# A change to a kernel

A Trainium2 kernel in Tile. Each change is traced through the code before it is run; then its result is given, and at the end why.

## The inputs

From the reference program:

~~~python
D_MODEL = 1024
BATCH = 1
SEQ = 1024
DEPTH = 1
DEC_BATCH = 1
DEC_SEQ = 32
PAST_LEN = 512
CHUNK = 64
N_PREV_CHUNKS = 8
BAND_PAST = N_PREV_CHUNKS * CHUNK
BAND = BAND_PAST + CHUNK
HEAD_DIM = 64
D_MIX = D_MODEL
D_A = D_MIX // 2
D_B = D_MIX - D_A
N_HEADS_A = D_A // HEAD_DIM
N_HEADS_B = D_B // HEAD_DIM
REL_CLIP = 128
SB_BLOCK = 128
D_PLE = 256
RMS_EPS = 1e-6
D_IN = 4 * D_A + 4 * D_B
ATTN_SCALE = HEAD_DIM ** -0.5
NEG_INF = -1e30
SPLIT_IDX = [int(v) for v in np.cumsum([D_A] * 4 + [D_B] * 4)[:-1]]
kernel_name = "hybrid_band_stickbreaking_stream_step"
_drawn_inputs = setup_inputs
def setup_inputs(seed: int = 0) -> dict:
    key = jax.random.key(seed)
    ks = jax.random.split(key, 16)
    f32 = jnp.float32
    la = min(BAND_PAST, PAST_LEN)
    nrm = lambda k, shape: jax.random.normal(k, shape, f32)
    return {
        "x_prompt": nrm(ks[0], (BATCH, SEQ, D_MODEL)),
        "x_sample": nrm(ks[1], (DEC_BATCH, DEC_SEQ, D_MODEL)),
        "p_prompt": nrm(ks[2], (DEPTH, BATCH, SEQ, D_PLE)),
        "p_sample": nrm(ks[3], (DEPTH, DEC_BATCH, DEC_SEQ, D_PLE)),
        "cache_a_k": nrm(ks[4], (DEPTH, DEC_BATCH, la, N_HEADS_A, HEAD_DIM)),
        "cache_a_v": nrm(ks[5], (DEPTH, DEC_BATCH, la, N_HEADS_A, HEAD_DIM)),
        "cache_b_k": nrm(ks[6], (DEPTH, DEC_BATCH, PAST_LEN, N_HEADS_B, HEAD_DIM)),
        "cache_b_v": nrm(ks[7], (DEPTH, DEC_BATCH, PAST_LEN, N_HEADS_B, HEAD_DIM)),
        "g_pre": 1.0 + 0.05 * nrm(ks[8], (DEPTH, D_MODEL)),
        "w_in": nrm(ks[9], (DEPTH, D_MODEL, D_IN)) * D_MODEL ** -0.5,
        "rel_bias": 0.1 * nrm(ks[10], (DEPTH, N_HEADS_A, 2 * REL_CLIP + 1)),
        "w_out": nrm(ks[11], (DEPTH, D_MIX, D_MODEL)) * D_MIX ** -0.5,
        "g_post": 1.0 + 0.05 * nrm(ks[12], (DEPTH, D_MODEL)),
        "w_ple": nrm(ks[13], (DEPTH, D_PLE, D_MODEL)) * D_PLE ** -0.5,
        "w_ple_gate": nrm(ks[14], (DEPTH, D_MODEL, D_MODEL)) * D_MODEL ** -0.5,
    }
def setup_inputs(seed=0):
    import zlib
    import numpy as np
    out = dict(_drawn_inputs(seed))
    spreads = {}
    factors = {'rel_bias': 6.319}
    for name, (base, spread) in spreads.items():
        noise = np.random.default_rng([zlib.crc32(name.encode()), seed]).standard_normal(out[name].shape)
        drawn = base * np.exp(spread * noise) if base else spread * noise
        out[name] = __import__('jax').numpy.asarray(drawn.astype(out[name].dtype))
    for name, factor in factors.items():
        out[name] = (out[name] * factor).astype(out[name].dtype)
    return out
~~~

## The kernel

This version passes the check below. Parts that the changes do not touch are left out, as marked.

~~~python
from contextlib import ExitStack
import concourse.bass as bass
import concourse.tile as tile
from concourse import mybir
from concourse.masks import make_identity
from concourse._compat import with_exitstack
F32 = mybir.dt.float32
F32R = mybir.dt.float32r
AF = mybir.ActivationFunctionType
ALU = mybir.AluOpType
P = 128
D = 1024
SEQ = 1024
NS = 32
T = SEQ + NS
CH = 352
NCH = 3
KD = 8
PAST = 512
HD = 64
NEG = -1e30
EPS = 1e-6
SCALE = HD ** -0.5
NT = 9
def f(ap):
    return ap.bitcast(F32)
# ... lines 27 to 33 left out
):
    nc = tc.nc
    dma = nc.sync.dma_start
    const = ctx.enter_context(tc.tile_pool(name="const", bufs=1))
    dram = ctx.enter_context(tc.tile_pool(name="scratch", bufs=1, space=bass.MemoryType.DRAM))
    ps = ctx.enter_context(tc.tile_pool(name="ps", bufs=1, space=bass.MemoryType.PSUM))
    PS_BUFS = {"mm": 2, "S": 3, "T": 2, "PV": 1}
    def psum(tag, name):
        return ps.tile([P, 512], F32, tag=tag, name=name, bufs=PS_BUFS[tag])
    o_dr = [dram.tile([8, P, 2 * P], F32, tag=f"o_dr{g}", name=f"o_dr{g}") for g in range(4)]
    os_dr = dram.tile([8, P, NS], F32, tag="os_dr", name="os_dr")
    g_dr = dram.tile([8, P, T], F32, tag="g_dr", name="g_dr")
    r_dr = dram.tile([8, 768], F32, tag="r_dr", name="r_dr")
    ple_dr = dram.tile([T, D], F32, tag="ple_dr", name="ple_dr")
    small = ctx.enter_context(tc.tile_pool(name="small", bufs=1))
    wpool = ctx.enter_context(tc.tile_pool(name="wpool", bufs=1, side="right"))
    top = ExitStack()
    hnp = top.enter_context(tc.tile_pool(name="hnp", bufs=1, side="right"))
    hnh = [hnp.tile([P, KD, CH], F32R, tag=f"hnh{c}", name=f"hnh{c}") for c in range(NCH)]
    hnl = [hnp.tile([P, KD, CH], F32R, tag=f"hnl{c}", name=f"hnl{c}") for c in range(NCH)]
    at2 = top.enter_context(tc.tile_pool(name="at2", bufs=1, side="right"))
    at_stack = ExitStack()
    ident = const.tile([P, P], F32, tag="ident", name="ident")
    make_identity(nc, ident)
    halfp = const.tile([P, 1], F32, tag="halfp", name="halfp")
    nc.gpsimd.memset(halfp, -0.5)
    maskb = const.tile([P, P], F32, tag="maskb", name="maskb")
    nc.gpsimd.memset(maskb, 0.0)
    nc.gpsimd.affine_select(
        out=maskb, in_=maskb, pattern=[[-1, P]], base=0, channel_multiplier=1,
        compare_op=ALU.is_gt, fill=NEG,
    )
    masks = const.tile([P, NS], F32, tag="masks", name="masks")
    for h in range(4):
        dma(masks[h * NS:(h + 1) * NS, :], maskb[0:NS, 0:NS])
    qsS = const.tile([P, 4, NS], F32, tag="qsS", name="qsS")
    ksS = const.tile([P, 4, NS], F32, tag="ksS", name="ksS")
    vsT = const.tile([NS, 4, P], F32, tag="vsT", name="vsT")
    at = at_stack.enter_context(tc.tile_pool(name="at", bufs=1))
    def rstd_of(ms, name, n):
        r = small.tile([P, 1], F32, tag="rstd", name=name, bufs=4)
        nc.gpsimd.tensor_scalar(r[0:n], ms[0:n], EPS, None, ALU.add)
        nc.gpsimd.tensor_tensor(r[0:n], r[0:n], halfp[0:n], ALU.pow)
        return r
    NAMES = ["qA", "kA", "vA", "gA", "qB", "kB", "vB", "gB"]
    def load_w(kind, p):
        c0 = NAMES.index(kind) * 512 + p * P
        out = []
        for kh in range(2):
            n = f"{kind}{p}_{kh}"
            raw = wpool.tile([P, 4, P], F32, tag="wr", name="wr_" + n, bufs=4)
            dma(raw, w_in[0, kh * 512:(kh + 1) * 512, c0:c0 + P].rearrange("(k p) c -> p k c", p=P))
            hi = wpool.tile([P, 4, P], F32R, tag="wh", name="wh_" + n, bufs=4)
            lo = wpool.tile([P, 4, P], F32R, tag="wl", name="wl_" + n, bufs=4)
            nc.vector.tensor_copy(hi, raw)
            nc.gpsimd.tensor_tensor(lo, raw, f(hi), ALU.subtract)
            out.append((hi, lo))
        return out
    def load_x(t):
        n = min(P, T - t * P)
        xt = at.tile([P, D], F32, tag="om", name=f"x{t}", bufs=3)
        dma(xt[0:n], x_prompt[0, t * P:t * P + n, :] if t < 8 else x_sample[0])
        return xt, n
    def norm_tile(t, xt, n, gp):
        sq = at.tile([P, D], F32, tag="be", name=f"sq{t}", bufs=3)
        ms = small.tile([P, 1], F32, tag="ms", name=f"ms{t}", bufs=4)
        nc.scalar.activation(sq[0:n], xt[0:n], AF.Square, scale=1.0 / 32.0, accum_out=ms[0:n])
        r = rstd_of(ms, f"rs{t}", n)
        nc.vector.scalar_tensor_tensor(sq[0:n], xt[0:n], r[0:n], gp[0:n], ALU.mult, ALU.mult)
        for kh in range(2):
            pt = psum("T", f"ptx{t}_{kh}")
            for k in range(4):
                nc.tensor.transpose(pt[:, k * P:k * P + n], sq[0:n, (kh * 4 + k) * P:(kh * 4 + k + 1) * P], ident[0:n, 0:n])
            src = pt.rearrange("p (k t) -> p k t", k=4)
            lo_t, end = t * P, t * P + n
            a = lo_t
            while a < end:
                c = a // CH
                b = min(end, (c + 1) * CH)
                dst = (slice(None), slice(kh * 4, kh * 4 + 4), slice(a - c * CH, b - c * CH))
                sv = src[:, :, a - lo_t:b - lo_t]
                nc.scalar.copy(hnh[c][dst], sv)
                nc.vector.tensor_tensor(hnl[c][dst], sv, f(hnh[c][dst]), ALU.subtract)
                a = b
    def bias_rows():
        rb = at.tile([8, 257], F32, tag="om", name="rb", bufs=3)
        dma(rb, rel_bias[0])
        R = at.tile([8, 768], F32, tag="be", name="R", bufs=3)
        nc.gpsimd.memset(R, 0.0)
        nc.vector.tensor_scalar(R[:, 256:768], R[:, 256:768], rb[:, 0:1], None, ALU.add)
        nc.vector.tensor_copy(R[:, 0:256], rb[:, 0:256][:, ::-1])
        dma(r_dr, R)
    def bias_src(h, rows, first, cols):
        base = r_dr[h:h + 1, 640 - first - cols:641 - first]
        return bass.AP(tensor=base.tensor, offset=base.offset, ap=[[1, rows], [1, cols]])
    KDh, KLD, Lq, V2 = {}, {}, {}, {}
    def halves(h):
        return slice(h * HD, (h + 1) * HD), slice((1 - h) * HD, (2 - h) * HD)
    def prep_k(nm, h, st):
        r, o = halves(h)
        kd = at.tile([P, SEQ], F32R, tag=f"kd{h}", name=f"kd{nm}{h}")
        kl = at.tile([P, SEQ], F32R, tag=f"kl{h}", name=f"kl{nm}{h}")
        nc.vector.tensor_copy(kd[r], st[r, 0:SEQ])
        nc.vector.tensor_tensor(kl[r], st[r, 0:SEQ], f(kd[r]), ALU.subtract)
        dma(f(kd[o]), f(kd[r]))
        dma(f(kl[o]), f(kl[r]))
        KDh[h], KLD[h] = kd, kl
    def prep_q(nm, h, st):
        r, o = halves(h)
        L = at.tile([P, SEQ], F32R, tag=f"L{h}", name=f"L{nm}{h}")
        nc.vector.tensor_copy(L[r], st[r, 0:SEQ])
        nc.vector.tensor_tensor(L[o], st[r, 0:SEQ], f(L[r]), ALU.subtract)
        Lq[h] = L
    def prep_v(nm, h, tok):
        r, o = halves(h)
        v2 = at.tile([P, 8, P], F32R, tag=f"v2{h}", name=f"v2{nm}{h}")
        nc.vector.tensor_copy(v2[:, :, r], tok[:, 0:8, r])
        nc.vector.tensor_tensor(v2[:, :, o], tok[:, 0:8, r], f(v2[:, :, r]), ALU.subtract)
        V2[h] = v2
    def sidx(ab, p):
        return (0 if ab == "A" else 4) + p
    def token_major(ab, p, src, nm, b0):
        out = at2.tile([P, NT, P], F32, tag="tok", name=f"{nm}t{ab}{p}", bufs=2)
        for g0 in range(b0, 8, 4):
            pt = psum("T", f"pt{nm}{ab}{p}_{g0}")
            for b in range(4):
                nc.tensor.transpose(pt[:, b * P:(b + 1) * P], src[:, (g0 + b) * P:(g0 + b + 1) * P], ident)
            nc.scalar.copy(out[:, g0:g0 + 4, :], pt.rearrange("p (b c) -> p b c", b=4))
        pt = psum("T", f"pt{nm}{ab}{p}_s")
        nc.tensor.transpose(pt[0:NS, 0:P], src[:, SEQ:T], ident)
        nc.scalar.copy(out[0:NS, 8, :], pt[0:NS, 0:P])
        return out
    def cache_out(ab, p, tok, o_p, o_s):
        b0 = 4 if ab == "A" else 0
        h2 = slice(2 * p, 2 * p + 2)
        dma(o_p[0, 0, :, h2, :].rearrange("(b p) h d -> p b (h d)", p=P), tok[:, b0:8, :])
        dma(o_s[0, 0, :, h2, :].rearrange("p h d -> p (h d)"), tok[0:NS, 8, :])
    src_of = {}
    def col_steps(j):
# ... lines 173 to 175 left out
        box = {}
        steps = []
        def mms(c, part):
            if part == 0:
                if c == 0:
                    ensure(j)
                    ensure(j + 1)
                    if k != "g":
                        box["st"] = at2.tile([P, T], F32, tag="stg", name=f"st{kind}{p}", bufs=3)
# ... lines 185 to 194 left out
            if k == "g":
                sg = at2.tile([P, CH], F32, tag="sg", name=f"sg{kind}{p}_{c}", bufs=2)
# ... lines 197 to 206 left out
        def after_q():
            src_of["q", ab, p] = box["st"]
            nc.gpsimd.tensor_scalar(qsS[:, n % 4, :], box["st"][:, SEQ:T], 1.0, 1.0, ALU.mult, ALU.mult)
        def after_k():
            src_of["k", ab, p] = box["st"]
            nc.gpsimd.tensor_scalar(ksS[:, n % 4, :], box["st"][:, SEQ:T], 1.0, 1.0, ALU.mult, ALU.mult)
        def out_k():
            tok = token_major(ab, p, box["st"], "k", 4 if ab == "A" else 0)
            cache_out(ab, p, tok, *((ak_p, ak_s) if ab == "A" else (bk_p, bk_s)))
        def after_v():
            tok = token_major(ab, p, box["st"], "v", 0)
            src_of["v", ab, p] = tok
            nc.gpsimd.tensor_scalar(vsT[:, n % 4, :], tok[0:NS, 8, :], 1.0, 1.0, ALU.mult, ALU.mult)
            cache_out(ab, p, tok, *((av_p, av_s) if ab == "A" else (bv_p, bv_s)))
        if k == "q":
            steps.append((0.0, after_q))
        elif k == "k":
            steps.append((0.0, after_k))
            steps.append((1.0, out_k))
        elif k == "v":
            steps.append((1.0, after_v))
        return steps
    def attention(ab, p, h):
        nm = f"{ab}{p}{h}"
        state = {}
        box = {}
        def begin():
            if ab == "A":
                bias = at2.tile([P, 640], F32, tag="bias", name=f"bias{nm}", bufs=2)
                dma(bias, bias_src(2 * p + h, P, 0, 640))
                nc.gpsimd.memset(bias[0:HD, 0:HD], NEG)
                nc.gpsimd.memset(bias[HD:P, 576:640], NEG)
                box["bias"] = bias
        def lo_block(i):
            return max(0, i - 4) if ab == "A" else 0
        def scores(i):
            L, kd, kl = Lq[h], KDh[h], KLD[h]
            b0 = lo_block(i)
            n = (i + 1 - b0) * P
            k0 = b0 * P
            cut = [0, 320, 640] if n == 640 else list(range(0, n, 512)) + [n]
            w0 = at.tile([P, SEQ + 1], F32, tag="om", name=f"om{nm}_{i}", bufs=3)
            w1 = at.tile([P, SEQ], F32, tag="be", name=f"be{nm}_{i}", bufs=3)
            pieces = []
            for j in range(len(cut) - 1):
                s = psum("S", f"S{nm}_{i}_{j}")[:, 0:cut[j + 1] - cut[j]]
                lhs = L[:, i * P:(i + 1) * P]
                ks = slice(k0 + cut[j], k0 + cut[j + 1])
                nc.tensor.matmul(s, lhs, kd[:, ks], start=True, stop=False)
                nc.tensor.matmul(s, lhs, kl[:, ks], start=False, stop=True)
                pieces.append((cut[j], cut[j + 1], s))
            if ab == "B":
                a, b, s = pieces[-1]
                dg = s[:, b - a - P:b - a]
                nc.vector.tensor_tensor(dg, dg, maskb, ALU.add)
                nc.gpsimd.memset(w0[:, n:n + 1], 1.0)
                for a, b, s in pieces:
                    nc.scalar.activation(w0[:, a:b], s, AF.Sigmoid, scale=-1.0)
                for a, b, s in pieces:
                    nc.scalar.activation(w1[:, a:b], s, AF.Sigmoid)
                rev = w0[:, 1:n + 1][:, ::-1]
                nc.vector.tensor_tensor_scan(rev, rev, rev, 1.0, ALU.mult, ALU.bypass)
                nc.gpsimd.tensor_tensor(w1[:, 0:n], w1[:, 0:n], w0[:, 1:n + 1], ALU.mult)
            else:
                m = small.tile([P, 4], F32, tag="stat", name=f"stat{nm}_{i}", bufs=6)
                for j, (a, b, s) in enumerate(pieces):
                    nc.vector.tensor_tensor_reduce(
                        w0[:, a:b], s, box["bias"][:, n - b:n - a][:, ::-1], 1.0,
                        -3e38 if j == 0 else m[:, j - 1:j], ALU.add, ALU.max, m[:, j:j + 1])
                last = len(pieces) - 1
                nc.vector.tensor_scalar(m[:, 2:3], m[:, last:last + 1], -1.0, None, ALU.mult)
                nc.scalar.activation(w1[:, 0:n], w0[:, 0:n], AF.Exp, bias=m[:, 2:3], accum_out=m[:, 3:4])
                nc.vector.reciprocal(m[:, 3:4], m[:, 3:4])
                nc.gpsimd.tensor_scalar(w1[:, 0:n], w1[:, 0:n], m[:, 3:4], 1.0, ALU.mult, ALU.mult)
            state[i] = w1
        wT = {}
        def weights_t(i):
            g, q = i // 2, (i % 2) * P
            gb = lo_block(2 * g)
            if i % 2 == 0:
                ng = 2 * g + 2 - gb
                wT[g] = [
                    (at.tile([P, 4, 2 * P], F32R, tag="wTh", name=f"wTh{nm}_{g}_{j}", bufs=4),
                     at.tile([P, 4, 2 * P], F32R, tag="wTl", name=f"wTl{nm}_{g}_{j}", bufs=4))
                    for j in range((ng + 3) // 4)
                ]
            b0 = lo_block(i)
            w1 = state.pop(i)
            b = b0
            while b <= i:
                j = (b - gb) // 4
                e = min(i + 1, gb + 4 * (j + 1))
                m = e - b
                pt = psum("T", f"ptw{nm}_{i}_{j}")
                for x in range(m):
                    nc.tensor.transpose(pt[:, x * P:(x + 1) * P], w1[:, (b - b0 + x) * P:(b - b0 + x + 1) * P], ident)
                hi, lo = wT[g][j]
                o = b - gb - 4 * j
                src = pt[:, 0:m * P].rearrange("p (b c) -> p b c", b=m)
                nc.scalar.copy(hi[:, o:o + m, q:q + P], src)
                nc.vector.tensor_tensor(lo[:, o:o + m, q:q + P], src, f(hi[:, o:o + m, q:q + P]), ALU.subtract)
                b = e
        def values(g):
            v2 = V2[h]
            gb = lo_block(2 * g)
            acc = psum("PV", f"PV{nm}_{g}")[:, 0:2 * P]
            order = [2 * g] + [b for b in range(gb, 2 * g + 2) if b != 2 * g]
            n = 0
# ... lines 315 to 324 left out
            ot = at.tile([P, 2 * P], F32, tag="ot", name=f"ot{nm}_{g}", bufs=3)
# ... lines 326 to 328 left out
        def cost(i):
            return i + 1 - lo_block(i)
# ... lines 331 to 337 left out
    def sample_attention(ab, gi):
        nm = f"s{ab}{gi}"
# ... lines 340 to 343 left out
        NK = PAST + NS
        bx = {}
        def load():
            Kc = at.tile([P, 4, 256], F32, tag="be", name="Kc" + nm, bufs=3)
            dma(Kc, ck[0, 0, :, h4, :].rearrange("(b p) h d -> p b (h d)", p=P))
            if ab == "A":
                bias = at2.tile([P, NK], F32, tag="bias", name="bias" + nm, bufs=2)
                for h in range(4):
                    dma(bias[h * NS:(h + 1) * NS, :], bias_src(4 * gi + h, NS, 0, NK))
                bx["bias"] = bias
            bx["Kc"] = Kc
        def queries():
            Qf = at.tile([P, 2, P], F32, tag="ot", name="Qf" + nm, bufs=3)
            Qh = at.tile([P, 2, P], F32R, tag="ot", name="Qh" + nm, bufs=3)
            Ql = at.tile([P, 2, P], F32R, tag="ot", name="Ql" + nm, bufs=3)
# ... lines 359 to 365 left out
            Kh = at.tile([P, 2, PAST], F32R, tag="wTh", name="Kh" + nm, bufs=4)
            Kl = at.tile([P, 2, PAST], F32R, tag="wTl", name="Kl" + nm, bufs=4)
            Knh = small.tile([P, 2, NS], F32R, tag="Knh", name="Knh" + nm)
            Knl = small.tile([P, 2, NS], F32R, tag="Knl", name="Knl" + nm)
# ... lines 370 to 379 left out
        def scores():
# ... lines 381 to 390 left out
            w0 = at.tile([P, SEQ + 1], F32, tag="om", name="w0" + nm, bufs=3)
            w1 = at.tile([P, SEQ], F32, tag="be", name="w1" + nm, bufs=3)
# ... lines 393 to 403 left out
            else:
                m = small.tile([P, 4], F32, tag="stat", name="stat" + nm, bufs=6)
# ... lines 406 to 414 left out
            Vc = at.tile([P, 4, 256], F32, tag="be", name="Vc" + nm, bufs=3)
            dma(Vc, cv[0, 0, :, h4, :].rearrange("(b p) h d -> p b (h d)", p=P))
            bx["Vc"] = Vc
        def weights():
            w1 = bx["w1"]
            wh = at.tile([P, 5, P], F32R, tag="wTh", name="wh" + nm, bufs=4)
            wl = at.tile([P, 5, P], F32R, tag="wTl", name="wl" + nm, bufs=4)
# ... lines 422 to 431 left out
            Vh = at.tile([P, 4, 256], F32R, tag="wTh", name="Vh" + nm, bufs=4)
            Vl = at.tile([P, 4, 256], F32R, tag="wTl", name="Vl" + nm, bufs=4)
            Vnh = small.tile([NS, 256], F32R, tag="Vnh", name="Vnh" + nm)
            Vnl = small.tile([NS, 256], F32R, tag="Vnl", name="Vnl" + nm)
# ... lines 436 to 441 left out
        def values():
# ... lines 443 to 447 left out
                        nc.tensor.matmul(acc, bx[w][:, b, :], bx["V" + v][:, b, :], start=(n == 0), stop=False)
# ... lines 449 to 451 left out
            Dg = small.tile([NS, 256], F32, tag="sD", name="D" + nm)
# ... lines 453 to 456 left out
        def out():
            pt = psum("T", f"pto{nm}")
            for a in range(2):
                nc.tensor.transpose(pt[:, a * NS:(a + 1) * NS], bx["Dg"][:, a * P:(a + 1) * P], ident[0:NS, 0:NS])
            Os = small.tile([P, 2, NS], F32, tag="sO", name="O" + nm)
            nc.vector.tensor_copy(Os, pt[:, 0:2 * NS].rearrange("p (a q) -> p a q", a=2))
            for a in range(2):
                dma(os_dr[s0 + a], Os[:, a, :])
        return [(0.0, load), (0.9, queries), (2.0, scores), (0.5, weights), (1.6, values), (0.2, out)]
    def load_square(src, k, hi, lo, nm, cols):
        raw = wpool.tile([P, 512], F32, tag="wr", name=f"{nm}r{k}_{cols.start}", bufs=4)
        dma(raw, src[0, k * P:(k + 1) * P, cols])
        nc.vector.tensor_copy(hi, raw)
        eng = nc.gpsimd if k % 2 else nc.vector
        eng.tensor_tensor(lo, raw, f(hi), ALU.subtract)
    HALF = [slice(0, 512), slice(512, 1024)]
    def rows_of(t):
        return t * P, min(P, T - t * P)
    def ple_steps(fa):
        W = {}
        def weights():
            for k in range(2):
                for q in range(2):
                    hi = wpool.tile([P, 512], F32R, tag="wh", name=f"wph{k}{q}", bufs=4)
                    lo = wpool.tile([P, 512], F32R, tag="wl", name=f"wpl{k}{q}", bufs=4)
                    load_square(w_ple, k, hi, lo, "wp", HALF[q])
                    W[k, q] = (hi, lo)
        box = {}
        def inputs(t):
            t0, n = rows_of(t)
            pp = fa.tile([P, 256], F32, tag="pp", name=f"pp{t}")
            dma(pp[0:n], p_prompt[0, 0, t0:t0 + n, :] if t < 8 else p_sample[0, 0])
            pt = psum("T", f"ptp{t}")
            for k in range(2):
                nc.tensor.transpose(pt[:, k * P:k * P + n], pp[0:n, k * P:(k + 1) * P], ident[0:n, 0:n])
            src = pt[:, 0:256].rearrange("p (k t) -> p k t", k=2)[:, :, 0:n]
            ph = fa.tile([P, 2, P], F32R, tag="ph", name=f"ph{t}")
            pl = fa.tile([P, 2, P], F32R, tag="pl", name=f"pl{t}")
            nc.scalar.copy(ph[:, :, 0:n], src)
            nc.vector.tensor_tensor(pl[:, :, 0:n], src, f(ph[:, :, 0:n]), ALU.subtract)
            out = fa.tile([P, D], F32, tag="h1", name=f"ple{t}", bufs=2)
            box[t] = (ph, pl, out)
        def product(t, q):
            t0, n = rows_of(t)
            ph, pl, out = box[t]
            acc = psum("mm", f"ple{t}_{q}")[0:n]
            i = 0
            for k in range(2):
                hi, lo = W[k, q]
                for a, b in ((ph, hi), (ph, lo), (pl, hi)):
                    nc.tensor.matmul(acc, a[:, k, 0:n], b, start=(i == 0), stop=(i == 5))
                    i += 1
            nc.scalar.copy(out[0:n, HALF[q]], acc)
            if q == 1:
                dma(ple_dr[t0:t0 + n, :], out[0:n])
        steps = [(0.0, weights)]
        for t in range(NT):
            steps.append((0.2, lambda t=t: inputs(t)))
            for q in range(2):
                steps.append((1.3, lambda t=t, q=q: product(t, q)))
        return steps
# ... lines 518 to 522 left out
    for n in range(-1, 7):
        a = len(order)
        ab, p = pairs[n + 1]
        order += [(k + ab, p) for k in "kqv"]
        for _ in range(share.get(n, 0)):
            order.append(gates.pop(0))
        span.append((a, len(order)))
    loaded = {}
    def ensure(j):
        if j < len(order) and j not in loaded:
            loaded[j] = load_w(*order[j])
    done = set()
    prep = {}
    for n, (ab, p) in enumerate(pairs):
        for h in range(2):
            for k, fn in (("k", prep_k), ("q", prep_q), ("v", prep_v)):
                prep[n, h, k] = lambda ab=ab, p=p, h=h, k=k, fn=fn: fn(f"{ab}{p}", h, src_of[k, ab, p])
    def prepare():
        for key in list(prep):
            n, h, k = key
            before = ("V", n - 1, h, 3) if k == "v" else ("S", n - 1, h, 7)
            if (k, *pairs[n]) in src_of and (n == 0 or before in done):
                prep.pop(key)()
    def attention_stream():
        units = [(n, h, i) for n in range(8) for h in range(2) for i in range(8)]
        heads = {(n, h): attention(*pairs[n], h) for n in range(8) for h in range(2)}
        seq = {n: [] for n in range(8)}
        def put(n, key, at_n):
            m, h = key[0], key[1]
            t, fn = heads[m, h][key[2:]]
            name = (key[2], m, h, key[3] if len(key) > 3 else 0)
            def run():
                fn()
                done.add(name)
            need = None
            if key[2] == "S" and key[3] == 0:
                need = [(m, h, "k"), (m, h, "q")]
            if key[2] == "V" and key[3] == 0:
                need = [(m, h, "v")]
            seq[at_n].append((t, run, need))
        for u in range(len(units) + 3):
            at_n = units[min(u, len(units) - 1)][0]
            if u >= 2:
                at_n = units[min(u - 2, len(units) - 1)][0]
            if u < len(units):
                n, h, i = units[u]
                if i == 0:
                    put(n, (n, h, "B"), at_n)
                put(n, (n, h, "S", i), at_n)
            if 2 <= u < len(units) + 2:
                n, h, i = units[u - 2]
                put(n, (n, h, "T", i), at_n)
            if 3 <= u:
                n, h, i = units[u - 3]
                if i % 2 == 1:
                    put(n, (n, h, "V", i // 2), at_n)
        return seq
    def weave(att, den):
        ta = sum(x[0] for x in att) or 1.0
        td = sum(x[0] for x in den) or 1.0
        ia = idn = 0
        pa = pd = 0.0
        while ia < len(att) or idn < len(den):
            take_a = ia < len(att) and (idn >= len(den) or pa / ta <= pd / td)
            if take_a and att[ia][2] and any(x in prep for x in att[ia][2]):
                assert idn < len(den)
                take_a = False
            if take_a:
                att[ia][1]()
                pa += att[ia][0]
                ia += 1
            else:
                den[idn][1]()
                pd += den[idn][0]
                idn += 1
            prepare()
    def with_sample(att, steps):
        out = list(att)
        gap = max(1, (len(att) - 6) // len(steps))
        for x, st in reversed(list(enumerate(steps))):
            out.insert(4 + x * gap, (st[0], st[1], None))
        return out
    GPRE = at.tile([P, D], F32, tag="wTl", name="gpre", bufs=4)
    xs = {}
    for t in range(3):
        xs[t] = load_x(t)
        if t == 0:
            dma(GPRE, g_pre[0:1, :].to_broadcast([P, D]))
    ensure(0)
    for t in range(3):
# ... lines 613 to 615 left out
    for c in range(NCH):
# ... lines 617 to 619 left out
        for j in range(2):
            for st in first[j][4 * c:4 * c + 4]:
                st[1]()
    bias_rows()
    for j in range(2):
        for st in first[j][12:]:
            st[1]()
            prepare()
    for st in first[2]:
        st[1]()
        prepare()
    seq = attention_stream()
    for n in range(7):
        den = []
        for j in range(*span[n + 1]):
            den += col_steps(j)
        att = seq[n]
        if n % 2 == 1:
            att = with_sample(att, sample_attention(pairs[n][0], pairs[n][1] // 2))
        weave(att, den)
    top.close()
    fa = ctx.enter_context(tc.tile_pool(name="fa", bufs=1, side="right"))
    woh = fa.tile([P, KD, D], F32R, tag="woh", name="woh")
    wol = fa.tile([P, KD, D], F32R, tag="wol", name="wol")
    GP = fa.tile([P, D], F32, tag="GP", name="GP")
    def load_wo():
        for k in range(KD):
            for q in range(2):
                load_square(w_out, k, woh[:, k, HALF[q]], wol[:, k, HALF[q]], "wo", HALF[q])
    den = ple_steps(fa)
    den[3:3] = [(0.0, load_wo), (0.0, lambda: dma(GP, g_post[0:1, :].to_broadcast([P, D])))]
    weave(with_sample(seq[7], sample_attention("B", 1)), den)
    at_stack.close()
    fb = ctx.enter_context(tc.tile_pool(name="fb", bufs=1))
    wgh = fb.tile([P, KD, D], F32R, tag="wgh", name="wgh")
    wgl = fb.tile([P, KD, D], F32R, tag="wgl", name="wgl")
    def out_load(t):
        t0, n = rows_of(t)
        oT = fa.tile([P, KD, P], F32, tag="oT", name=f"oT{t}", bufs=2)
        gT = fa.tile([P, KD, P], F32, tag="gT", name=f"gT{t}", bufs=1)
        osrc = o_dr[t // 2][:, :, t % 2 * P:t % 2 * P + P] if t < 8 else os_dr
        dma(oT[:, :, 0:n], osrc.rearrange("k p t -> p k t"))
        dma(gT[:, :, 0:n], g_dr[:, :, t0:t0 + n].rearrange("k p t -> p k t"))
        xt = fa.tile([P, D], F32, tag="x2", name=f"x2_{t}", bufs=2)
        dma(xt[0:n], x_prompt[0, t0:t0 + n, :] if t < 8 else x_sample[0])
        nc.gpsimd.tensor_tensor(oT[:, :, 0:n], oT[:, :, 0:n], gT[:, :, 0:n], ALU.mult)
        oh, ol = [], []
        for q in range(2):
            hi = wpool.tile([P, 4, P], F32R, tag="wh", name=f"oh{t}_{q}", bufs=4)
            lo = wpool.tile([P, 4, P], F32R, tag="wl", name=f"ol{t}_{q}", bufs=4)
            src = oT[:, q * 4:q * 4 + 4, 0:n]
            nc.vector.tensor_copy(hi[:, :, 0:n], src)
            nc.vector.tensor_tensor(lo[:, :, 0:n], src, f(hi[:, :, 0:n]), ALU.subtract)
            oh.append(hi)
            ol.append(lo)
        return xt, oh, ol
    def out_proj(t, xt, oh, ol):
        t0, n = rows_of(t)
        ys = []
        ms = small.tile([P, 2], F32, tag="ms2", name=f"ms2_{t}", bufs=2)
        h1 = fa.tile([P, D], F32, tag="h1", name=f"h1_{t}", bufs=2)
        for q in range(2):
            y = psum("mm", f"y{t}_{q}")[0:n]
            i = 0
            for k in range(KD):
                for a, b in ((oh, woh), (oh, wol), (ol, woh)):
                    nc.tensor.matmul(y, a[k // 4][:, k % 4, 0:n], b[:, k, HALF[q]], start=(i == 0), stop=(i == 23))
                    i += 1
            nc.scalar.activation(h1[0:n, HALF[q]], y, AF.Square, scale=1.0 / 32.0, accum_out=ms[0:n, q:q + 1])
            ys.append(y)
        nc.gpsimd.tensor_tensor(ms[0:n, 0:1], ms[0:n, 0:1], ms[0:n, 1:2], ALU.add)
        r = rstd_of(ms[:, 0:1], f"r2_{t}", n)
        for q in range(2):
            nc.vector.scalar_tensor_tensor(h1[0:n, HALF[q]], ys[q], r[0:n], GP[0:n, HALF[q]], ALU.mult, ALU.mult)
            nc.gpsimd.tensor_tensor(h1[0:n, HALF[q]], h1[0:n, HALF[q]], xt[0:n, HALF[q]], ALU.add)
        return h1
    def gate_out(t, h1):
        t0, n = rows_of(t)
        hh = fb.tile([P, KD, P], F32R, tag="hh", name=f"hh{t}")
        hl = fb.tile([P, KD, P], F32R, tag="hl", name=f"hl{t}")
        for q in range(2):
            pt = psum("T", f"pth{t}_{q}")
            for k in range(4):
                nc.tensor.transpose(pt[:, k * P:k * P + n], h1[0:n, (q * 4 + k) * P:(q * 4 + k + 1) * P], ident[0:n, 0:n])
            src = pt.rearrange("p (k t) -> p k t", k=4)[:, :, 0:n]
            ks = slice(q * 4, q * 4 + 4)
            nc.scalar.copy(hh[:, ks, 0:n], src)
            nc.vector.tensor_tensor(hl[:, ks, 0:n], src, f(hh[:, ks, 0:n]), ALU.subtract)
        ot = fb.tile([P, D], F32, tag="o2", name=f"o2_{t}", bufs=2)
        pl = fb.tile([P, D], F32, tag="pl2", name=f"pl2_{t}", bufs=1)
        dma(pl[0:n], ple_dr[t0:t0 + n, :])
        for q in range(2):
            gt = psum("S", f"gt{t}_{q}")[0:n]
            i = 0
            for k in range(KD):
                for a, b in ((hh, wgh), (hh, wgl), (hl, wgh)):
                    nc.tensor.matmul(gt, a[:, k, 0:n], b[:, k, HALF[q]], start=(i == 0), stop=(i == 23))
                    i += 1
            nc.scalar.activation(ot[0:n, HALF[q]], gt, AF.Sigmoid)
            nc.vector.tensor_tensor(ot[0:n, HALF[q]], ot[0:n, HALF[q]], pl[0:n, HALF[q]], ALU.mult)
            nc.gpsimd.tensor_tensor(ot[0:n, HALF[q]], ot[0:n, HALF[q]], h1[0:n, HALF[q]], ALU.add)
        dma(y_p[0, t0:t0 + n, :] if t < 8 else y_s[0], ot[0:n])
    tiles = [0, 1, 2, 3, 8, 4, 5, 6, 7]
    nxt = out_load(tiles[0])
    for k in range(KD):
        for q in range(2):
            load_square(w_gate, k, wgh[:, k, HALF[q]], wgl[:, k, HALF[q]], "wg", HALF[q])
    prev = None
    for x, t in enumerate(tiles):
        cur = nxt
        if x + 1 < NT:
            nxt = out_load(tiles[x + 1])
        h1 = out_proj(t, *cur)
        if prev is not None:
            gate_out(*prev)
        prev = (t, h1)
    gate_out(*prev)
_INS = [
    "x_prompt", "x_sample", "p_prompt", "p_sample",
    "cache_a_k", "cache_a_v", "cache_b_k", "cache_b_v",
    "g_pre", "w_in", "rel_bias", "w_out", "g_post", "w_ple", "w_ple_gate",
]
_OUTS = [
# ... lines 743 to 748 left out
def kernel(**inputs):
# ... lines 750 to 752 left out
    from concourse.bass_utils import run_bass_kernel_spmd as _run
    nc = _bacc.Bacc("TRN2", target_bir_lowering=False, num_devices=1, dynamic_dma_scratch_size=1024)
    arrays, args = {}, []
    for name in _INS:
        a = _np.ascontiguousarray(inputs[name])
        arrays[f"in_{name}_dram"] = a
        args.append(nc.dram_tensor(f"in_{name}_dram", a.shape, mybir.dt.from_np(a.dtype), kind="ExternalInput").ap())
    for i, shape in enumerate(_OUTS):
        args.append(nc.dram_tensor(f"out_{i}_dram", shape, F32, kind="ExternalOutput").ap())
    with _tile.TileContext(nc) as tc:
        stream_step(tc, *args)
    r = _run(nc, [arrays], core_ids=[0])
    return tuple(r.results[0][f"out_{i}_dram"] for i in range(len(_OUTS)))
~~~

## The check

Each version is built for the chip and then run in the instruction-level simulator with its race detector on. The run must end, and the outputs must be finite and agree with the reference within bounds. A version can fail by a data race, a semaphore race, a deadlock, NaN or inf, wrong values, a read of memory that it has not written, or a refusal by the build. The simulator fills memory that was never written with NaN and refuses most reads of bytes that still belong to an earlier tile. Tile gives a tile its slot at its first write; tiles of one tag take their slots in the order in which the code first writes them, while other ready work may be reordered; a deadlock over slots is found when the kernel is built.

## Change 1, to the kernel above

~~~diff
--- before.py
+++ after.py
@@ -69,7 +69,9 @@
     qsS = const.tile([P, 4, NS], F32, tag="qsS", name="qsS")
     ksS = const.tile([P, 4, NS], F32, tag="ksS", name="ksS")
     vsT = const.tile([NS, 4, P], F32, tag="vsT", name="vsT")
+    at0 = ctx.enter_context(tc.tile_pool(name="at0", bufs=1))
     at = at_stack.enter_context(tc.tile_pool(name="at", bufs=1))
+    opnd = [at0, at]
     def rstd_of(ms, name, n):
         r = small.tile([P, 1], F32, tag="rstd", name=name, bufs=4)
         nc.gpsimd.tensor_scalar(r[0:n], ms[0:n], EPS, None, ALU.add)
@@ -131,8 +133,8 @@
         return slice(h * HD, (h + 1) * HD), slice((1 - h) * HD, (2 - h) * HD)
     def prep_k(nm, h, st):
         r, o = halves(h)
-        kd = at.tile([P, SEQ], F32R, tag=f"kd{h}", name=f"kd{nm}{h}")
-        kl = at.tile([P, SEQ], F32R, tag=f"kl{h}", name=f"kl{nm}{h}")
+        kd = opnd[h].tile([P, SEQ], F32R, tag=f"kd{h}", name=f"kd{nm}{h}")
+        kl = opnd[h].tile([P, SEQ], F32R, tag=f"kl{h}", name=f"kl{nm}{h}")
         nc.vector.tensor_copy(kd[r], st[r, 0:SEQ])
         nc.vector.tensor_tensor(kl[r], st[r, 0:SEQ], f(kd[r]), ALU.subtract)
         dma(f(kd[o]), f(kd[r]))
@@ -140,13 +142,13 @@
         KDh[h], KLD[h] = kd, kl
     def prep_q(nm, h, st):
         r, o = halves(h)
-        L = at.tile([P, SEQ], F32R, tag=f"L{h}", name=f"L{nm}{h}")
+        L = opnd[h].tile([P, SEQ], F32R, tag=f"L{h}", name=f"L{nm}{h}")
         nc.vector.tensor_copy(L[r], st[r, 0:SEQ])
         nc.vector.tensor_tensor(L[o], st[r, 0:SEQ], f(L[r]), ALU.subtract)
         Lq[h] = L
     def prep_v(nm, h, tok):
         r, o = halves(h)
-        v2 = at.tile([P, 8, P], F32R, tag=f"v2{h}", name=f"v2{nm}{h}")
+        v2 = opnd[h].tile([P, 8, P], F32R, tag=f"v2{h}", name=f"v2{nm}{h}")
         nc.vector.tensor_copy(v2[:, :, r], tok[:, 0:8, r])
         nc.vector.tensor_tensor(v2[:, :, o], tok[:, 0:8, r], f(v2[:, :, r]), ALU.subtract)
         V2[h] = v2
@@ -244,7 +246,7 @@
             b0 = lo_block(i)
             n = (i + 1 - b0) * P
             k0 = b0 * P
-            cut = [0, 320, 640] if n == 640 else list(range(0, n, 512)) + [n]
+            cut = [0, n] if n <= 512 else [0, n // 2, n]
             w0 = at.tile([P, SEQ + 1], F32, tag="om", name=f"om{nm}_{i}", bufs=3)
             w1 = at.tile([P, SEQ], F32, tag="be", name=f"be{nm}_{i}", bufs=3)
             pieces = []
@@ -283,7 +285,7 @@
         def weights_t(i):
             g, q = i // 2, (i % 2) * P
             gb = lo_block(2 * g)
-            if i % 2 == 0:
+            if g not in wT:
                 ng = 2 * g + 2 - gb
                 wT[g] = [
                     (at.tile([P, 4, 2 * P], F32R, tag="wTh", name=f"wTh{nm}_{g}_{j}", bufs=4),
@@ -544,7 +546,9 @@
             if (k, *pairs[n]) in src_of and (n == 0 or before in done):
                 prep.pop(key)()
     def attention_stream():
-        units = [(n, h, i) for n in range(8) for h in range(2) for i in range(8)]
+        units = [(n, h, i) for n in range(8) for h in range(2)
+                 for i in (range(7, -1, -1) if (n, h) == (7, 1) else range(8))]
+        first_i = {(n, h): 7 if (n, h) == (7, 1) else 0 for n in range(8) for h in range(2)}
         heads = {(n, h): attention(*pairs[n], h) for n in range(8) for h in range(2)}
         seq = {n: [] for n in range(8)}
         def put(n, key, at_n):
@@ -555,9 +559,9 @@
                 fn()
                 done.add(name)
             need = None
-            if key[2] == "S" and key[3] == 0:
+            if key[2] == "S" and key[3] == first_i[m, h]:
                 need = [(m, h, "k"), (m, h, "q")]
-            if key[2] == "V" and key[3] == 0:
+            if key[2] == "V" and key[3] == first_i[m, h] // 2:
                 need = [(m, h, "v")]
             seq[at_n].append((t, run, need))
         for u in range(len(units) + 3):
@@ -566,7 +570,7 @@
                 at_n = units[min(u - 2, len(units) - 1)][0]
             if u < len(units):
                 n, h, i = units[u]
-                if i == 0:
+                if i == first_i[n, h]:
                     put(n, (n, h, "B"), at_n)
                 put(n, (n, h, "S", i), at_n)
             if 2 <= u < len(units) + 2:
@@ -574,7 +578,7 @@
                 put(n, (n, h, "T", i), at_n)
             if 3 <= u:
                 n, h, i = units[u - 3]
-                if i % 2 == 1:
+                if i % 2 != first_i[n, h] % 2:
                     put(n, (n, h, "V", i // 2), at_n)
         return seq
     def weave(att, den):
@@ -596,11 +600,11 @@
                 pd += den[idn][0]
                 idn += 1
             prepare()
+    SAMPLE_AT = [1, 11, 16, 24, 30, 35]
     def with_sample(att, steps):
         out = list(att)
-        gap = max(1, (len(att) - 6) // len(steps))
-        for x, st in reversed(list(enumerate(steps))):
-            out.insert(4 + x * gap, (st[0], st[1], None))
+        for at_, st in reversed(list(zip(SAMPLE_AT, steps))):
+            out.insert(at_, (st[0], st[1], None))
         return out
     GPRE = at.tile([P, D], F32, tag="wTl", name="gpre", bufs=4)
     xs = {}
@@ -647,93 +651,122 @@
             for q in range(2):
                 load_square(w_out, k, woh[:, k, HALF[q]], wol[:, k, HALF[q]], "wo", HALF[q])
     den = ple_steps(fa)
-    den[3:3] = [(0.0, load_wo), (0.0, lambda: dma(GP, g_post[0:1, :].to_broadcast([P, D])))]
+    den[1:1] = [(8.0, lambda: None)]
+    den[5:5] = [(0.0, load_wo), (0.0, lambda: dma(GP, g_post[0:1, :].to_broadcast([P, D])))]
     weave(with_sample(seq[7], sample_attention("B", 1)), den)
     at_stack.close()
     fb = ctx.enter_context(tc.tile_pool(name="fb", bufs=1))
     wgh = fb.tile([P, KD, D], F32R, tag="wgh", name="wgh")
     wgl = fb.tile([P, KD, D], F32R, tag="wgl", name="wgl")
+    TILES = [7, 6, 5, 8, 4, 3, 2, 1, 0]
+    par = {t: x % 2 for x, t in enumerate(TILES)}
+    def put_parts(hl, q, src, n):
+        up = hl[0][q][:, :, 0:n]
+        dn = hl[0][q][:, :, n:2 * n] if n < P else hl[1][q][:, :, 0:n]
+        nc.scalar.copy(up, src)
+        nc.vector.tensor_tensor(dn, src, f(up), ALU.subtract)
+    def product(acc_tag, name, hl, W, n, cols):
+        wh, wl = W
+        if n == P:
+            acc = psum(acc_tag, name)[:, 0:cols.stop - cols.start]
+            ops = ((hl[0], wh), (hl[0], wl), (hl[1], wh))
+            m = P
+        else:
+            acc = psum(acc_tag, name)[0:2 * n, 0:cols.stop - cols.start]
+            ops = ((hl[0], wh), (hl[0], wl))
+            m = 2 * n
+        i, last = 0, KD * len(ops) - 1
+        for k in range(KD):
+            for a, b in ops:
+                nc.tensor.matmul(acc, a[k // 4][:, k % 4, 0:m], b[:, k, cols], start=(i == 0), stop=(i == last))
+                i += 1
+        return acc
+    def joined(acc, pool, name, n):
+        if n == P:
+            return acc
+        y = pool.tile([P, 512], F32, tag="join", name=name, bufs=2)
+        nc.scalar.copy(y[0:n], acc[n:2 * n])
+        nc.vector.tensor_tensor(y[0:n], acc[0:n], y[0:n], ALU.add)
+        return y[0:n]
     def out_load(t):
         t0, n = rows_of(t)
         oT = fa.tile([P, KD, P], F32, tag="oT", name=f"oT{t}", bufs=2)
-        gT = fa.tile([P, KD, P], F32, tag="gT", name=f"gT{t}", bufs=1)
         osrc = o_dr[t // 2][:, :, t % 2 * P:t % 2 * P + P] if t < 8 else os_dr
         dma(oT[:, :, 0:n], osrc.rearrange("k p t -> p k t"))
-        dma(gT[:, :, 0:n], g_dr[:, :, t0:t0 + n].rearrange("k p t -> p k t"))
         xt = fa.tile([P, D], F32, tag="x2", name=f"x2_{t}", bufs=2)
         dma(xt[0:n], x_prompt[0, t0:t0 + n, :] if t < 8 else x_sample[0])
-        nc.gpsimd.tensor_tensor(oT[:, :, 0:n], oT[:, :, 0:n], gT[:, :, 0:n], ALU.mult)
-        oh, ol = [], []
+        tags = (("kd0", "kl0"), ("L0", "v20"))[par[t]]
+        both = [at0.tile([P, KD, P], F32R, tag=tg, name=f"o{tg}_{t}") for tg in tags]
+        hl = [[x[:, 0:4, :], x[:, 4:8, :]] for x in both]
         for q in range(2):
-            hi = wpool.tile([P, 4, P], F32R, tag="wh", name=f"oh{t}_{q}", bufs=4)
-            lo = wpool.tile([P, 4, P], F32R, tag="wl", name=f"ol{t}_{q}", bufs=4)
-            src = oT[:, q * 4:q * 4 + 4, 0:n]
-            nc.vector.tensor_copy(hi[:, :, 0:n], src)
-            nc.vector.tensor_tensor(lo[:, :, 0:n], src, f(hi[:, :, 0:n]), ALU.subtract)
-            oh.append(hi)
-            ol.append(lo)
-        return xt, oh, ol
-    def out_proj(t, xt, oh, ol):
+            ks = slice(q * 4, q * 4 + 4)
+            gT = fa.tile([P, 4, P], F32, tag="gT", name=f"gT{t}_{q}", bufs=1)
+            dma(gT[:, :, 0:n], g_dr[ks, :, t0:t0 + n].rearrange("k p t -> p k t"))
+            nc.gpsimd.tensor_tensor(oT[:, ks, 0:n], oT[:, ks, 0:n], gT[:, :, 0:n], ALU.mult)
+            put_parts(hl, q, oT[:, ks, 0:n], n)
+        return xt, hl
+    class Tile:
+        pass
+    def out_half(o, t, q, xt, hl):
         t0, n = rows_of(t)
-        ys = []
-        ms = small.tile([P, 2], F32, tag="ms2", name=f"ms2_{t}", bufs=2)
-        h1 = fa.tile([P, D], F32, tag="h1", name=f"h1_{t}", bufs=2)
+        if q == 0:
+            o.ms = small.tile([P, 2], F32, tag="ms2", name=f"ms2_{t}", bufs=2)
+            o.h1 = fa.tile([P, D], F32, tag="h1", name=f"h1_{t}", bufs=2)
+            o.y = []
+        y = product("mm", f"y{t}_{q}", hl, (woh, wol), n, HALF[q])
+        y = joined(y, fb, f"yj{t}_{q}", n)
+        nc.scalar.activation(o.h1[0:n, HALF[q]], y, AF.Square, scale=1.0 / 32.0, accum_out=o.ms[0:n, q:q + 1])
+        o.y.append(y)
+        if q == 0:
+            return
+        nc.gpsimd.tensor_tensor(o.ms[0:n, 0:1], o.ms[0:n, 0:1], o.ms[0:n, 1:2], ALU.add)
+        r = rstd_of(o.ms[:, 0:1], f"r2_{t}", n)
         for q in range(2):
-            y = psum("mm", f"y{t}_{q}")[0:n]
-            i = 0
-            for k in range(KD):
-                for a, b in ((oh, woh), (oh, wol), (ol, woh)):
-                    nc.tensor.matmul(y, a[k // 4][:, k % 4, 0:n], b[:, k, HALF[q]], start=(i == 0), stop=(i == 23))
-                    i += 1
-            nc.scalar.activation(h1[0:n, HALF[q]], y, AF.Square, scale=1.0 / 32.0, accum_out=ms[0:n, q:q + 1])
-            ys.append(y)
-        nc.gpsimd.tensor_tensor(ms[0:n, 0:1], ms[0:n, 0:1], ms[0:n, 1:2], ALU.add)
-        r = rstd_of(ms[:, 0:1], f"r2_{t}", n)
-        for q in range(2):
-            nc.vector.scalar_tensor_tensor(h1[0:n, HALF[q]], ys[q], r[0:n], GP[0:n, HALF[q]], ALU.mult, ALU.mult)
-            nc.gpsimd.tensor_tensor(h1[0:n, HALF[q]], h1[0:n, HALF[q]], xt[0:n, HALF[q]], ALU.add)
-        return h1
-    def gate_out(t, h1):
+            nc.vector.scalar_tensor_tensor(o.h1[0:n, HALF[q]], o.y[q], r[0:n], GP[0:n, HALF[q]], ALU.mult, ALU.mult)
+            nc.gpsimd.tensor_tensor(o.h1[0:n, HALF[q]], o.h1[0:n, HALF[q]], xt[0:n, HALF[q]], ALU.add)
+    def turn(o, t):
         t0, n = rows_of(t)
-        hh = fb.tile([P, KD, P], F32R, tag="hh", name=f"hh{t}")
-        hl = fb.tile([P, KD, P], F32R, tag="hl", name=f"hl{t}")
+        o.pl = fb.tile([P, D], F32, tag="pl2", name=f"pl2_{t}", bufs=1)
+        dma(o.pl[0:n], ple_dr[t0:t0 + n, :])
+        o.parts = [[wpool.tile([P, 4, P], F32R, tag=tg, name=f"h{tg}{t}_{q}", bufs=4) for q in range(2)] for tg in ("wh", "wl")]
         for q in range(2):
             pt = psum("T", f"pth{t}_{q}")
             for k in range(4):
-                nc.tensor.transpose(pt[:, k * P:k * P + n], h1[0:n, (q * 4 + k) * P:(q * 4 + k + 1) * P], ident[0:n, 0:n])
+                nc.tensor.transpose(pt[:, k * P:k * P + n], o.h1[0:n, (q * 4 + k) * P:(q * 4 + k + 1) * P], ident[0:n, 0:n])
             src = pt.rearrange("p (k t) -> p k t", k=4)[:, :, 0:n]
-            ks = slice(q * 4, q * 4 + 4)
-            nc.scalar.copy(hh[:, ks, 0:n], src)
-            nc.vector.tensor_tensor(hl[:, ks, 0:n], src, f(hh[:, ks, 0:n]), ALU.subtract)
-        ot = fb.tile([P, D], F32, tag="o2", name=f"o2_{t}", bufs=2)
-        pl = fb.tile([P, D], F32, tag="pl2", name=f"pl2_{t}", bufs=1)
-        dma(pl[0:n], ple_dr[t0:t0 + n, :])
-        for q in range(2):
-            gt = psum("S", f"gt{t}_{q}")[0:n]
-            i = 0
-            for k in range(KD):
-                for a, b in ((hh, wgh), (hh, wgl), (hl, wgh)):
-                    nc.tensor.matmul(gt, a[:, k, 0:n], b[:, k, HALF[q]], start=(i == 0), stop=(i == 23))
-                    i += 1
-            nc.scalar.activation(ot[0:n, HALF[q]], gt, AF.Sigmoid)
-            nc.vector.tensor_tensor(ot[0:n, HALF[q]], ot[0:n, HALF[q]], pl[0:n, HALF[q]], ALU.mult)
-            nc.gpsimd.tensor_tensor(ot[0:n, HALF[q]], ot[0:n, HALF[q]], h1[0:n, HALF[q]], ALU.add)
-        dma(y_p[0, t0:t0 + n, :] if t < 8 else y_s[0], ot[0:n])
-    tiles = [0, 1, 2, 3, 8, 4, 5, 6, 7]
-    nxt = out_load(tiles[0])
+            put_parts(o.parts, q, src, n)
+    def gate_out(o, t, last):
+        t0, n = rows_of(t)
+        step = 256 if last else 512
+        for c0 in range(0, D, step):
+            cols = slice(c0, c0 + step)
+            ot = fb.tile([P, 512], F32, tag="o2", name=f"o2_{t}_{c0}", bufs=2)[0:n, 0:step]
+            gt = product("S", f"gt{t}_{c0}", o.parts, (wgh, wgl), n, cols)
+            gt = joined(gt, fb, f"gj{t}_{c0}", n)
+            nc.scalar.activation(ot, gt, AF.Sigmoid)
+            nc.vector.tensor_tensor(ot, ot, o.pl[0:n, cols], ALU.mult)
+            eng = nc.vector if last else nc.gpsimd
+            eng.tensor_tensor(ot, ot, o.h1[0:n, cols], ALU.add)
+            dma(y_p[0, t0:t0 + n, cols] if t < 8 else y_s[0][:, cols], ot)
+    nxt = out_load(TILES[0])
     for k in range(KD):
         for q in range(2):
             load_square(w_gate, k, wgh[:, k, HALF[q]], wgl[:, k, HALF[q]], "wg", HALF[q])
     prev = None
-    for x, t in enumerate(tiles):
+    for x, t in enumerate(TILES):
         cur = nxt
         if x + 1 < NT:
-            nxt = out_load(tiles[x + 1])
-        h1 = out_proj(t, *cur)
+            nxt = out_load(TILES[x + 1])
+        o = Tile()
+        out_half(o, t, 0, *cur)
         if prev is not None:
-            gate_out(*prev)
-        prev = (t, h1)
-    gate_out(*prev)
+            turn(*prev)
+        out_half(o, t, 1, *cur)
+        if prev is not None:
+            gate_out(*prev, False)
+        prev = (o, t)
+    turn(*prev)
+    gate_out(*prev, True)
 _INS = [
     "x_prompt", "x_sample", "p_prompt", "p_sample",
     "cache_a_k", "cache_a_v", "cache_b_k", "cache_b_v",
~~~

### Trace

1. Hunks in order.
   - `at0` pool added beneath `at`; `opnd = [at0, at]` moves `kd0`, `kl0`, `L0`, `v20` (4096 bytes each).
   - `cut` in attention scores: piece widths in the `S` banks.
   - `if g not in wT`: when the `wTh`/`wTl` tiles are named.
   - `attention_stream`: unit (7,1) runs i = 7..0, with `first_i` in the `need`, `B` and `V` rules.
   - `SAMPLE_AT`: sample steps inserted at fixed indices.
   - `den`: an 8.0-cost no-op at index 1; `load_wo` later.
   - Tail: new tile order, operands in the `at0` tags, `gT` halved, `put_parts`, `product`, `joined` (tag `join`), `turn`; `hh`/`hl` removed, `o2` halved.

2. Does `at0` upset the pool stack or the space? `at0` enters `ctx` before `at`; `at_stack.close()` removes only `at`, which lies above it, and `fb` then opens above `at0`. Tail bytes per partition:
   - const: 512+32+512+128+512+512+2048 = 4256.
   - printed `small` tags, padded to 32 bytes: 4352.
   - `wpool`: 24576.
   - `fa`: 65536+4096+3×1024+8192+8192+2048+8192 = 99328.
   - `at0`: 16384.
   - `fb`: 65536+4096 (`o2`)+4096 (`pl2`)+4096 (`join`) = 77824.

   The total is 226720. The Trainium skill's SBUF page gives 224 KiB active, 229376; less the 1024 bytes of `dynamic_dma_scratch_size` that is 228352. It fits by about 1,500 bytes, unless unseen `small` tags exceed that. In the attention phase the 16 KiB merely moves between pools.

3. Does the new `cut` exceed a bank or split the diagonal? n = 128..512 gives one piece; 640 gives 320+320, 768 gives 384+384, 896 gives 448+448, 1024 gives 512+512. No piece passes 512 fp32. `dg` is the last 128 columns of a final piece at least 128 wide. At most two pieces means `m[:, 0:2]` for maxima, so columns 2 and 3 stay free.

4. Descending order for (7,1). `units` yields i = 7,6,...,0. `B` and the k/q `need` attach to i = 7. `V` follows when `i % 2 != 1`, that is after i = 6,4,2,0, giving V3, V2, V1, V0; the v `need` attaches to `7 // 2 = 3`. T7 finds 3 not in `wT` and creates two pairs (blocks 0-7, `ng = 8`). T6 reuses them and fills q = 0:128 for blocks 0-6. Block 7, first half, remains unwritten, as with ascending order; the `values` lines that choose columns are partly left out. The same bytes are written in either order.

5. Can slots deadlock with `SAMPLE_AT`? For n ≥ 1 the items run 0 S2, 1 T0, 2 V3 of the previous head, 3 S3, 4 T1, 5 S4, 6 T2, 7 V0, 8 S5, 9 T3, 10 S6, 11 T4, 12 V1, 13 S7, 14 T5, 15 B, 16 S', 17 T6, 18 V2, 19 S', 20 T7, 21 S', 22 T', 23 V3, 24 S', ...
   - `be`, three slots: `Kc` (before 1) waits for T0, which has its input. S3, S4, S5 and S6 each wait for a T two units back that is ready.
   - Before 16, sample `w1` joins S6 and S7; `Vc` waits for T6, and S' for T7. The next S' waits for the T at item 22 or for sample weights.
   - `wTh`, four slots: before 11, g1 (1) + `Kh` (1) + g2 (2) = 4. At T6, g2 (2) + g3 (2) with `Kh` finished = 4. At item 22 in n = 7, g3 (2) + g3' (2) = 4; V3 then frees two for `wh` and `Vh`. T5' (27) needs two, freed by V3' (28), whose inputs T7' and T6' precede it and need no new slot.

   Each wait points to ready work, so no cycle appears in the printed lines.

6. `bias`, two slots: at index 1 the live ones are the current h0 bias and the sample's. B at 15 takes the slot freed by S7 at 13. In seq[7] both are kind B, and the printed guards skip `at2`.

7. `prep_v` for (7,1) waits on ("V",6,1,3), which is item 2 of seq[7], after `top.close()`. It reads `tok` from `at2`. Could `fa` writes precede it? The no-op makes pd/td 8/33.2 right after `weights`, so attention runs through item 2 and `prepare()` before `inputs(0)` or `load_wo`. The change places that read earlier than the first `fa` write.

8. Tail operands. Parities alternate: tile 7 uses `kd0`/`kl0`, 6 uses `L0`/`v20`, 5 uses `kd0`/`kl0` again. `out_load` of 5 is written after both `out_half` calls for 7, so a one-buffer tag never needs a later reader to release it. Tile bytes, 8×128×4 = 4096, match the earlier tiles. `gT`, one buffer, is consumed by the multiply before q = 1 reloads it.

9. Tile 8, n = 32. `put_parts` writes columns 0:32 and 32:64 of `hl[0][q]`; `product` reads `0:m` = 0:64, all written. `hl[1]` and the `wl` parts are named but neither written nor read; a slot comes only at first write. Rows 0:32 hold hi×(wh+wl) and rows 32:64 lo×(wh+wl). `joined` copies rows 32:64 to partitions 0:32 by ScalarE, then VectorE adds one PSUM input and one SBUF input. The PSUM page of the Trainium skill limits VectorE to one PSUM tensor, and that holds. The extra lo×wl term only adds accuracy.

10. Are `join`, `mm`, `h1` long-lived enough? `yj8_0` and `yj8_1` fill both `join` slots until `scalar_tensor_tensor`; the `gj` tiles follow later. `mm` holds y0 and y1 until the same instruction, with `turn` using only `T`. `h1` holds prev and current; the next waits for `gate_out(prev)`, already written. `o.parts` takes two of four `wh` and `wl` slots, and `pl2` is read by its own `gate_out` before the next `turn`.

11. Last tile is t = 0: four 256-column groups, each in its own `S` tile with its own `start`, stored to disjoint columns of `y_p`. GpSimd meets only SBUF operands, among them `oT`, `gT`, `ms`, `h1`, `xt`, `ot`. TILES covers 0..8 once.

12. Forecast: no fault follows from the printed lines. The riskiest new access is tile 8's 64-row product, closed by `dn = hl[0][q][:, :, n:2 * n] if n < P`. What remains is the space margin of about 1,500 bytes and the left-out lines, so a pass is expected.

Verdict before the run: it passes the check (chance of passing: 85 in 100).

### Result

The version passed the check.

## Why change 1 passed

A near version deadlocked:

~~~text
DeadlockException: Deadlock detected!
Tile x2_3_9153 (needed by I-9154, InstDMACopy from kernel.py::697) is waiting for a slot of tag 'x2' of pool 'fa' (bufs=2); all of that tag's slots are held by x2_4_9005, x2_8_8847.
Tile okd0_2_9303 (needed by I-9308, InstTensorCopy from kernel.py::666) is waiting for a slot of tag 'kd0' of pool 'at0' (bufs=1); all of that tag's slots are held by okd0_4_9007.
Tile yj8_1_9079 (needed by I-9080, InstTensorCopy from kernel.py::688) is waiting for a slot of tag 'join' of pool 'fb' (bufs=1); all of that tag's slots are held by yj8_0_9038.
[cut]
~~~

From that version to this one:

~~~diff
--- before.py
+++ after.py
@@ -685,5 +685,5 @@
         if n == P:
             return acc
-        y = pool.tile([P, 512], F32, tag="join", name=name, bufs=1)
+        y = pool.tile([P, 512], F32, tag="join", name=name, bufs=2)
         nc.scalar.copy(y[0:n], acc[n:2 * n])
         nc.vector.tensor_tensor(y[0:n], acc[0:n], y[0:n], ALU.add)
@@ -741,5 +741,5 @@
         for c0 in range(0, D, step):
             cols = slice(c0, c0 + step)
-            ot = fb.tile([P, 512], F32, tag="o2", name=f"o2_{t}_{c0}", bufs=3)[0:n, 0:step]
+            ot = fb.tile([P, 512], F32, tag="o2", name=f"o2_{t}_{c0}", bufs=2)[0:n, 0:step]
             gt = product("S", f"gt{t}_{c0}", o.parts, (wgh, wgl), n, cols)
             gt = joined(gt, fb, f"gj{t}_{c0}", n)
~~~

The easiest place to break was tile 8, the only one with `n` = 32, for which `joined` takes a `join` tile. `out_half` calls it once per half and keeps both results through `o.y.append(y)`. The first release needs `scalar_tensor_tensor`, which reads `o.y[q]` with `r`; `r` comes from `o.ms`, whose second column is written by the Square that reads the second joined tile. So both tiles must live together.

The line that holds is `tag="join", name=name, bufs=2`. With `bufs=1`, the near version's message says `yj8_1_9079` waits for tag `join`, held by `yj8_0_9038`: the second half needs the slot, and the slot's release needs the second half. That cycle is in the code and the message names both tiles.

The waits for `x2` and `kd0` are likely downstream: `x2_8_8847` is read by the final add after `scalar_tensor_tensor`, and tile 4's work likely stalls behind. The message is cut, so that part is not pinned.

The deciding rule, from the code and the message, is that a tag needs as many slots as tiles that must be live before the first release. The near version gave no program, so nothing of it reaches a chip; how the passing version behaves on a chip is not run.

The trace in hindsight. The forecast was right. Step 10 decided it: `yj8_0` and `yj8_1` fill both `join` slots until `scalar_tensor_tensor`, exactly the pair in the near message.

Recounted: the tail sum is 226720 bytes against about 228,200, leaving about 1,500; the added costs are 23.4 + 1.8 + 8 = 33.2; item 2 of `seq[7]` is the earlier head's V3.

Step 12 named the 64-row product as the riskiest access; the near run shows the `join` slot count was at least as fragile, and step 10 had closed it.

The build settles the space doubt of step 2 and the slot doubts of step 5. Steps 4 and 6 rested partly on left-out lines: the column choice in `values` and the `pairs` order.

To carry over. When a change moves a result from PSUM into a pooled tile inside a per-half loop, count how many such tiles stay live until the first instruction that releases one, and check that the tag's `bufs` covers that count, including for the one short tile.
